# A change to a kernel

A Trainium2 kernel in Tile. Each change is traced through the code before it is run; then its result is given, and at the end why.

## The inputs

From the reference program:

~~~python
D_MODEL = 1024
BATCH = 1
SEQ = 256
DEPTH = 1
HEAD_DIM = 64
RMS_EPS = 1e-6
NEG_INF = -1e30
ATTN_SCALE = HEAD_DIM ** -0.5
POOL_WIDTH = 512
POOL_GROUPS = 4
POOL_GROUP_DIM = POOL_WIDTH // POOL_GROUPS
POOL_WINDOWS = (2, 4, 8, 16)
SWA_Q_HEADS = 8
SWA_KV_HEADS = 2
SWA_GROUP = SWA_Q_HEADS // SWA_KV_HEADS
SWA_WINDOW = 128
SWA_BLOCK = 128
SWA_WIDTH = SWA_Q_HEADS * HEAD_DIM
SWA_KV_WIDTH = SWA_KV_HEADS * HEAD_DIM
MOBA_HEADS = 8
MOBA_BLOCK = 256
MOBA_TOPK = 3
MOBA_Q_CHUNK = 64
MOBA_WIDTH = MOBA_HEADS * HEAD_DIM
N_BRANCH = 3
IN_SIZES = (POOL_WIDTH, POOL_WIDTH,
            SWA_WIDTH, SWA_KV_WIDTH, SWA_KV_WIDTH, SWA_WIDTH,
            MOBA_WIDTH, MOBA_WIDTH, MOBA_WIDTH, MOBA_WIDTH,
            N_BRANCH * D_MODEL)
IN_WIDTH = sum(IN_SIZES)
DEPTH_2 = 2
CHUNK = 64
LEFT_CHUNKS = 8
BAND_CHUNKS = LEFT_CHUNKS + 1
BAND = BAND_CHUNKS * CHUNK
MIX_WIDTH = D_MODEL
RWKV_WIDTH = MIX_WIDTH // 2
ATT_WIDTH = MIX_WIDTH - RWKV_WIDTH
DECAY_LORA = 64
def setup_inputs(seed=0):
    out = dict(first_inputs(seed))
    for name, value in second_inputs(seed + 1).items():
        if name != "x":
            out[name + "_2"] = value
    return out
def setup_inputs(seed=0):
    import zlib
    import numpy as np
    out = dict(_drawn_inputs(seed))
    spreads = {}
    factors = {'sink_logits': 8.0,
     'l0_a0_2': 3.565,
     'l0_k_k_2': 4.249,
     'l0_lnx_b_2': 6.618,
     'l1_pw1_b_2': 6.966,
     'l1_dw_b_2': 3.564,
     'l1_ln_b_2': 7.48,
     'l1_pw2_b_2': 4.721}
    for name, (base, spread) in spreads.items():
        noise = np.random.default_rng([zlib.crc32(name.encode()), seed]).standard_normal(out[name].shape)
        drawn = base * np.exp(spread * noise) if base else spread * noise
        out[name] = __import__('jax').numpy.asarray(drawn.astype(out[name].dtype))
    for name, factor in factors.items():
        out[name] = (out[name] * factor).astype(out[name].dtype)
    return out
~~~

## The kernel

This version passes the check below. Parts that the changes do not touch are left out, as marked.

~~~python
import math
from contextlib import ExitStack
import numpy as np
import concourse.bass as bass
import concourse.tile as tile
from concourse import mybir
from concourse._compat import with_exitstack
F32 = mybir.dt.float32
F32R = mybir.dt.float32r
BF16 = mybir.dt.bfloat16
AF = mybir.ActivationFunctionType
ALU = mybir.AluOpType
AX = mybir.AxisListType
P = 128
S = 256
KT = 8
NEG = -1e30
EXP_HALF = math.exp(-0.5)
IN1_BLOCKS = (
    list(range(18, 22)) + list(range(22, 26)) + list(range(26, 30)) + list(range(8, 12)) + [12, 13]
    + list(range(0, 8)) + list(range(14, 18)) + list(range(30, 34)) + list(range(34, 58))
)
IN2_BLOCKS = [4, 5, 6, 7, 12, 0, 1, 2, 3, 8, 9, 10, 11, 14, 15, 16, 17, 13] + list(range(18, 26))
NQ = 6
NWARM = 12
SWA_PERM = [0, 4, 1, 5, 2, 6, 3, 7]
PK = {}
_PK_FIELDS = [
    ("norm_g", 8), ("final_norm_g", 8), ("pool_scale", 4), ("sink", 8), ("l0_norm_mix", 8), ("mu", 14),
    ("w0", 4), ("a0", 4), ("k_k", 4), ("k_a", 4), ("r_k", 4), ("lnx_w", 4), ("lnx_b", 4),
    ("l0_norm_ffn", 8), ("l1_norm_mix", 8), ("pw1_b", 16), ("dw_b", 8), ("ln_w", 8), ("ln_b", 8),
    ("pw2_b", 8), ("l1_norm_ffn", 8), ("final_norm", 8), ("dw", 248), ("taps", 8 * 4 * NQ),
]
_o = 0
for _n, _w in _PK_FIELDS:
    PK[_n] = (_o, _w)
    _o += _w
NPK = _o
CS = {}
_CS_FIELDS = [
    ("ident", 128), ("bones", 128), ("reset", 256), ("mq", 128), ("mk", 128),
    ("mdT", 64), ("eye64", 64), ("eye16", 256), ("sel", 4), ("hs", 32), ("hb", 128), ("eye32", 32),
]
_o = 0
for _n, _w in _CS_FIELDS:
    CS[_n] = (_o, _w)
    _o += _w
NCS = _o
def _consts():
    p = np.arange(P)[:, None]
    c = np.zeros((P, NCS), np.float32)
    def put(name, value):
        o, w = CS[name]
        c[:, o:o + w] = value
    r = p % 64
    j = np.arange(64)[None, :]
    put("ident", np.eye(P))
    put("bones", p // 64 == np.arange(P)[None, :] // 64)
    put("reset", np.broadcast_to(np.arange(S)[None, :] % 64 != 0, (P, S)))
    upper = r < j
    same = r // 16 == j // 16
    put("mq", np.concatenate([-1.0 * (upper & ~same), 1.0 * (r <= j)], 1))
    put("mk", np.concatenate([1.0 * upper, 1.0 * (r <= j)], 1))
    put("mdT", 1.0 * (upper & same))
    put("eye64", r == j)
    put("eye16", np.eye(16).reshape(1, 256))
    put("eye32", np.arange(32)[None, :] == p % 32)
    put("sel", np.concatenate([p % 2 == 0, p % 2 == 1, p // 32 % 2 == 0, p // 32 % 2 == 1], 1))
    put("hs", np.arange(32)[None, :] == p // 64)
    put("hb", np.arange(P)[None, :] // 64 == p % 32)
    k = np.arange(S)[None, :]
    moba = np.where(k <= 128 + p, 0.0, NEG)
    swa = np.where((k <= 128 + p) & (k > p), 0.0, NEG)
    swa[:, 128:] = moba[:, 128:]
    inv = [np.broadcast_to(1.0 / np.minimum(np.arange(S) + 1, w), (P, S)) for w in (2, 4, 8, 16)]
    early = np.concatenate([moba, swa] + inv, 1).astype(np.float32)
    return c, early
def _blocks(w, blocks):
    k, n = w.shape
    a = w.reshape(k // P, P, n // P, P).transpose(2, 1, 0, 3)
    return a[blocks].reshape(len(blocks), P, -1)
def _chan(v):
    return v.reshape(-1, P).T
def layout(d):
    x = d["x"][0]
    out = {"xT": x.T.reshape(KT, P, S).transpose(1, 0, 2)}
    w_in = d["w_in"][0].copy()
    for base in (1024, 1792):
        w_in[:, base:base + 512] = d["w_in"][0][:, base:base + 512].reshape(1024, 8, 64)[:, SWA_PERM].reshape(1024, 512)
    w_b = d["w_proj_b"][0].reshape(8, 64, 1024)[SWA_PERM].reshape(512, 1024)
    proj = np.concatenate([_blocks(w, list(range(8))).reshape(8, P, 4, P)
                           for w in (d["w_proj_a"][0], w_b, d["w_proj_c"][0])], 2)
    proj = proj.reshape(4, 2, P, 12, P).transpose(0, 2, 1, 3, 4).reshape(4, P, 3, 1024)
    proj = proj.transpose(0, 2, 1, 3).reshape(12, P, 1024)
    wo = _blocks(d["l0_w_out_2"], list(range(8))).reshape(4, 2, P, 2, 4, P)
    wo = wo.transpose(3, 0, 2, 1, 4, 5).reshape(8, P, 1024)
    def down(w):
        a = _blocks(w, list(range(8))).reshape(8, P, 4, 1024)
        return a.transpose(0, 2, 1, 3).reshape(32, P, 1024)
    pw2 = d["l1_pw2_2"]
    tail = _blocks(pw2[512:], list(range(8))).reshape(4, 2, P, 512).transpose(0, 2, 1, 3).reshape(4, P, 1024)
    pw2 = np.concatenate([pw2[:512].reshape(4, P, 1024), tail], 0)
    glu = [b for m in range(8) for b in (m, m + 8)]
    out["wall"] = np.concatenate([
        _blocks(w_in, IN1_BLOCKS), proj, _blocks(d["w_out"][0], list(range(8))),
        _blocks(d["l0_w_in_2"], IN2_BLOCKS), wo,
        _blocks(d["l0_ffn_up_2"], list(range(32))), down(d["l0_ffn_down_2"]),
        _blocks(d["l1_pw1_2"], glu), pw2,
        _blocks(d["l1_ffn_up_2"], list(range(32))), down(d["l1_ffn_down_2"]),
    ], 0)
    pk = np.zeros((P, NPK), np.float32)
    def put(name, value):
        o, w = PK[name]
        pk[:, o:o + w] = value
    put("norm_g", _chan(d["norm_g"][0]))
    put("final_norm_g", _chan(d["final_norm_g"]))
    put("pool_scale", _chan(d["pool_scale"][0]))
    put("sink", np.broadcast_to(d["sink_logits"][0][SWA_PERM], (P, 8)))
    put("l0_norm_mix", _chan(d["l0_norm_mix_2"]))
    put("mu", _chan(d["l0_shift_mu_2"]))
    for n in ("w0", "a0", "k_k", "k_a", "r_k", "lnx_w", "lnx_b", "norm_ffn"):
        name = "l0_norm_ffn" if n == "norm_ffn" else n
        put(name, _chan(d[f"l0_{n}_2"]))
    for n in ("norm_mix", "pw1_b", "dw_b", "ln_w", "ln_b", "pw2_b", "norm_ffn"):
        name = f"l1_{n}" if n.startswith("norm") else n
        put(name, _chan(d[f"l1_{n}_2"]))
    put("final_norm", _chan(d["final_norm_2"]))
    put("dw", d["l1_dw_2"].T.reshape(KT, P, 31).transpose(1, 0, 2).reshape(P, 248))
    t = d["l1_dw_2"][:4 * NQ].reshape(NQ, 4, KT, 4, 32)
    put("taps", t.transpose(1, 4, 2, 0, 3).reshape(P, -1))
    out["pk"] = pk
    out["cst"], out["early"] = _consts()
    out["lora"] = np.concatenate([np.concatenate([d["l0_w2_2"], d["l0_a2_2"]], 0), d["l0_g2_2"]], 1)
    out["poolw"] = d["pool_w"][0].transpose(1, 0, 2).reshape(P, 512)
    rb = d["l0_rel_bias_2"][:, ::-1]
    rb = np.concatenate([np.repeat(rb[:, :1], 127, 1), rb, np.repeat(rb[:, -1:], 128, 1)], 1)
    out["rel"] = np.stack([rb[:, 127 - p:127 - p + S] for p in range(P)])
    return {k: np.ascontiguousarray(v) for k, v in out.items()}
IN_NAMES = ["xT", "wall", "pk", "cst", "early", "poolw", "lora", "rel"]
NUNITS = 264
DEPTH = 3
RAW = 2
class Weights:
    def __init__(self, nc, wall, raw, hl):
        self.nc, self.wall, self.raw, self.hl = nc, wall, raw, hl
        self.rawt = {}
        self.ready = {}
        self.loaded = 0
        self.n = 0
    def load(self, g):
        nc = self.nc
        while self.loaded <= min(g, NUNITS // RAW - 1):
            i = self.loaded
            t = self.raw.tile([P, RAW, 1024], F32, tag="raw", name=f"raw{i}")
            src = self.wall[i * RAW:(i + 1) * RAW].rearrange("g p f -> p g f")
            if i == 0:
                nc.sync.dma_start(t[:, 0, 0:512], src[:, 0, 0:512])
                nc.sync.dma_start(t[:, 0, 512:1024], src[:, 0, 512:1024])
                nc.sync.dma_start(t[:, 1], src[:, 1])
            elif i < 3:
                nc.sync.dma_start(t[:, 0], src[:, 0])
                nc.sync.dma_start(t[:, 1], src[:, 1])
            else:
                nc.sync.dma_start(t, src)
            self.rawt[i] = t
            self.loaded += 1
    def upto(self, u):
        nc = self.nc
        while self.n <= min(u, NUNITS - 1):
            n = self.n
            g, j = divmod(n, RAW)
            self.load(g)
            src = self.rawt[g][:, j, :]
            hi = self.hl.tile([P, 1024], F32R, tag="wh", name=f"wh{n}")
            lo = self.hl.tile([P, 1024], F32R, tag="wl", name=f"wl{n}")
            for a, b in ([(0, 512), (512, 1024)] if n < 2 else [(0, 1024)]):
                nc.scalar.activation(hi[:, a:b], src[:, a:b], AF.Copy)
                nc.vector.tensor_tensor(lo[:, a:b], src[:, a:b], hi.bitcast(F32)[:, a:b], op=ALU.subtract)
            self.ready[n] = (hi, lo)
            self.n += 1
    def get(self, u, ahead=DEPTH):
        self.upto(u + ahead)
        return self.ready.pop(u)
def drain(*gens):
    live = list(gens)
    while live:
        for g in list(live):
            if next(g, "end") == "end":
                live.remove(g)
@with_exitstack
def network(ctx: ExitStack, tc, xT, wall, pk, cst, early, poolw, lora, rel, out):
    nc = tc.nc
    V, A, G, T = nc.vector, nc.scalar, nc.gpsimd, nc.tensor
    keep = ctx.enter_context(tc.tile_pool(name="keep", bufs=1))
    rawp = ctx.enter_context(tc.tile_pool(name="rawp", bufs=3))
    hlp = ctx.enter_context(tc.tile_pool(name="hlp", bufs=DEPTH + 1))
    act = ctx.enter_context(tc.tile_pool(name="act", bufs=1))
    psm = ctx.enter_context(tc.tile_pool(name="psm", bufs=1, space=bass.MemoryType.PSUM))
    uid = [0]
    def nm(s):
        uid[0] += 1
        return f"{s}{uid[0]}"
    def s4(name, dt=F32):
        return act.tile([P, 4, S], dt, tag="s4", bufs=26, name=nm(name))
    def s1w(name):
        return act.tile([P, 288], F32, tag="s1", bufs=18, name=nm(name))
    def s1(name):
        return s1w(name)[:, :S]
    PS = {"mm": 3, "at": 3, "aux": 2}
    def psum(tag, name):
        return psm.tile([P, 512], F32, tag=tag, bufs=PS[tag], name=nm(name))
    def mmps(name):
        return psum("mm", name)[:, :S]
    pkt = keep.tile([P, NPK], F32, name="pkt")
    cs = keep.tile([P, NCS], F32, name="cs")
    xr = keep.tile([P, KT, S], F32, name="xr")
    eps = keep.tile([P, 4], F32, name="eps")
    ones = keep.tile([P, P], F32, name="ones")
    warm2 = keep.tile([P, 1], F32, name="warm2")
    V.memset(eps[:, 0:1], 1e-6)
    V.memset(eps[:, 1:2], 1e-5)
    V.memset(eps[:, 2:3], 64e-5)
    V.memset(eps[:, 3:4], 1e-12)
    W = Weights(nc, wall, rawp, hlp)
    A.activation(warm2, eps[:, 0:1], AF.Sqrt)
    warm = act.tile([P, 512], BF16, tag="s1", bufs=18, name="warm")
    V.memset(warm, 0.0)
    V.memset(ones, 1.0)
    nc.scalar.dma_start(pkt[:, 0:KT], pk[:, 0:KT])
    nc.sync.dma_start(xr[:, 0:2], xT[:, 0:2])
    nc.scalar.dma_start(xr[:, 2:4], xT[:, 2:4])
    W.load(0)
    nc.scalar.dma_start(xr[:, 4:8], xT[:, 4:8])
    W.load(1)
    nc.sync.dma_start(pkt[:, KT:], pk[:, KT:])
    W.load(2)
    nc.sync.dma_start(cs, cst)
    wps = psum("aux", "warm")
    for i in range(NWARM):
        T.matmul(wps, warm[:, :P], warm, start=True, stop=True)
    def par(name, i):
        o, _ = PK[name]
        return pkt[:, o + i:o + i + 1]
    def parw(name):
        o, w = PK[name]
        return pkt[:, o:o + w]
    def con(name):
        o, w = CS[name]
        return cs[:, o:o + w]
    ident = con("ident")
    def mm(ps, l, r, start, stop, **kw):
        T.matmul(ps, l, r, start=start, stop=stop, **kw)
    def split(h, l, src, gain=None):
        if gain is None:
            A.activation(h, src, AF.Copy)
            V.tensor_tensor(l, src, h.bitcast(F32), op=ALU.subtract)
        else:
            A.activation(h, src, AF.Copy, scale=gain)
            V.scalar_tensor_tensor(l, src, gain, h.bitcast(F32), op0=ALU.mult, op1=ALU.subtract)
    class Pair:
        def __init__(self, name, n=KT):
            self.h = [s4(name + "h", F32R) for _ in range(n // 4)]
            self.l = [s4(name + "l", F32R) for _ in range(n // 4)]
        def at(self, k):
            return self.h[k // 4][:, k % 4, :], self.l[k // 4][:, k % 4, :]
        def put(self, k, src, gain=None):
            h, l = self.at(k)
            split(h, l, src, gain)
    def tiles(ps, w, off, pair, kts, first, last, **kw):
        hi, lo = w
        for i, kt in enumerate(kts):
            wh = hi[:, (off + i) * P:(off + i + 1) * P]
            wl = lo[:, (off + i) * P:(off + i + 1) * P]
            xh, xl = pair.at(kt)
            st = first and i == 0
            sp = last and i == len(kts) - 1
            mm(ps, wh, xh, st, False, **kw)
            mm(ps, wh, xl, False, False, **kw)
            mm(ps, wl, xh, False, sp, **kw)
    class Norm:
        def __init__(self, eng=None):
            self.acc = None
            self.eng = eng or V
        def add(self, src, gain=None):
            g = 1.0 if gain is None else gain
            if self.acc is None:
                self.acc = s1("acc")
                A.activation(self.acc, src, AF.Square, scale=g)
            else:
                sq = s1("sq")
                A.activation(sq, src, AF.Square, scale=g)
                self.eng.tensor_tensor(self.acc, self.acc, sq, op=ALU.add)
        def total(self):
            ps = psum("aux", "ss")[:, :S]
            mm(ps, ones, self.acc, True, True)
            return ps
    last_sd = [None]
    def rsq(src, scale, epsi, name):
        sd = s1("sd")
        last_sd[0] = A.activation(sd, src, AF.Sqrt, scale=scale, bias=eps[:, epsi:epsi + 1]).ins
        R = s1(name)
        V.reciprocal(R, sd)
        return R
    def rsq_wide(parts, scale, epsi):
        ss = psum("aux", "ss")[:, 0:2]
        for b in range(2):
            for i, src in enumerate(parts):
                mm(ss[:, b:b + 1], src[:, b * P:(b + 1) * P], ones[:, 0:1], b == 0 and i == 0, i == len(parts) - 1,
                   skip_group_check=True)
        st = act.tile([P, 8], F32, tag="st", bufs=6, name=nm("st"))
        last_sd[0] = A.activation(st[:, 0:2], ss, AF.Sqrt, scale=scale, bias=eps[:, epsi:epsi + 1]).ins
        V.reciprocal(st[:, 2:4], st[:, 0:2])
        R = psum("aux", "R")[:, :S]
        for b in range(2):
            mm(R[:, b * P:(b + 1) * P], st[:, 2 + b:3 + b].to_broadcast([P, P]), ident, b == 0, True, skip_group_check=True)
        return R
    unit = [0]
    def nextw(ahead=DEPTH):
        unit[0] += 1
        return W.get(unit[0] - 1, ahead)
    def lin_steps(pair, done):
        ps = mmps("lin")
        w = nextw()
        for k in range(8):
            tiles(ps, (w[0][:, k * P:], w[1][:, k * P:]), 0, pair, [k], k == 0, k == 7)
            if k == 7:
                done(ps)
            yield
    def lin8(pair, tag="mm", ahead=DEPTH):
        ps = psum(tag, "lin")[:, :S]
        tiles(ps, nextw(ahead), 0, pair, range(8), True, True)
        return ps
    def evac(dst, pair, R, tag="mm"):
        V.tensor_tensor(dst, lin8(pair, tag), R, op=ALU.mult)
    def tokens(dst, src, n):
        for b in range(2):
            ps = psum("aux", "tok")
            for i in range(n):
                T.transpose(ps[:, i * P:(i + 1) * P], src[:, i, b * P:(b + 1) * P], ident)
            A.activation(dst[:, b, :n * P], ps[:, :n * P], AF.Copy)
    last_exp = [None]
    class Head:
        def __init__(self, q, k, vt, vo, e, mask, po, sink=None, done=None):
            self.__dict__.update(q=q, k=k, vt=vt, vo=vo, e=e, mask=mask, po=po, sink=sink, done=done)
            self.rows = slice(64 * e, 64 * e + 64)
        def scores(self):
            q, k, mask, sink, rows = self.q, self.k, self.mask, self.sink, self.rows
            ps = psum("at", "sc")
            mm(ps[:, 0:256], q[rows, 128:256], k[rows, :], True, True)
            mm(ps[:, 256:384], q[rows, 0:128], k[rows, 0:128], True, True)
            sm = act.tile([P, 384], F32, tag="sm", bufs=4, name=nm("sm"))
            st = act.tile([P, 8], F32, tag="st", bufs=6, name=nm("st"))
            init = NEG if sink is None else sink
            V.tensor_tensor_reduce(sm[:, 0:256], ps[:, 0:256], mask, scale=0.125, scalar=init,
                                   op0=ALU.add, op1=ALU.max, accum_out=st[:, 0:1])
            V.tensor_tensor_reduce(sm[:, 256:384], ps[:, 256:384], mask[:, 128:256], scale=0.125, scalar=init,
                                   op0=ALU.add, op1=ALU.max, accum_out=st[:, 1:2])
            V.tensor_scalar(st[:, 2:4], st[:, 0:2], -1.0, None, op0=ALU.mult)
# ... lines 359 to 367 left out
        def flip(self):
            pt = psum("at", "pt")
            for i in range(3):
                T.transpose(pt[:, i * P:(i + 1) * P], self.sm[:, i * P:(i + 1) * P], ident)
            self.pT = act.tile([P, 384], F32, tag="pT", bufs=3, name=nm("pT"))
            A.activation(self.pT, pt[:, 0:384], AF.Copy)
        def values(self):
            vt, pT, rows = self.vt, self.pT, self.rows
            vo = slice(self.vo, self.vo + 64)
            po = self.po()
            mm(po[rows, 128:256], vt[:, 0, vo], pT[:, 0:128], True, False)
            mm(po[rows, 128:256], vt[:, 1, vo], pT[:, 128:256], False, True)
            mm(po[rows, 0:128], vt[:, 0, vo], pT[:, 256:384], True, True)
            if self.done:
                self.done(po)
    def heads(specs, lag=1):
        hs = []
        n = len(specs)
        for i in range(n + lag + 1):
# ... lines 387 to 392 left out
            if i < n:
                hs.append(specs[i]())
                hs[i].scores()
                yield
    def pairs(q, k, vt, dst, kslot, vslot, mask, sink=None, lag=1, tag="at"):
        specs = []
        for pr in range(4):
            box = []
            def po(box=box):
                if not box:
                    box.append(psum(tag, "po"))
                return box[0]
            for e in range(2):
                def done(p, pr=pr):
                    A.activation(dst[:, pr, :], p[:, :S], AF.Copy)
                def make(pr=pr, e=e, po=po, done=done if e else None):
                    return Head(q[:, pr, :], k[:, kslot(pr), :], vt, vslot(pr, e), e, mask(pr, e), po,
                                sink=sink(pr, e) if sink else None, done=done)
# ... lines 411 to 419 left out
    cq, ck, cv = s4("cq"), s4("ck"), s4("cv")
    with tc.manual_schedule(engines={mybir.EngineType.PE}):
        first = [lin8(x1, t, 0) for t in ("mm", "mm")]
        first.append(lin8(x1, "mm", 1))
        sq = [s4("sq"), s4("sq")]
        for i in range(2):
            A.activation(sq[i], xr[:, 4 * i:4 * i + 4], AF.Square)
        V.tensor_tensor(sq[0], sq[0], sq[1], op=ALU.add)
# ... lines 428 to 453 left out
    def step(gen):
        for _ in range(3):
            next(gen, None)
# ... lines 457 to 477 left out
        src = ax[g][:, :16 + S]
# ... lines 479 to 491 left out
    for _ in swa:
# ... lines 493 to 515 left out
    g12 = keep.tile([P, KT], F32, name="g12")
    omu = keep.tile([P, 14], F32, name="omu")
    oma = keep.tile([P, 4], F32, name="oma")
# ... lines 519 to 553 left out
    RR = rsq(nb.total(), 1.0 / 1024, 3, "RR")
    Ra = s1("Ra")
    A.activation(Ra, na.total(), AF.Sqrt, scale=1.0 / 1024, bias=eps[:, 0:1])
# ... lines 557 to 562 left out
    def shifted(dst, block, ps):
        u, d = s1("sh"), s1w("dif")
        G.memset(d[:, 0:1], 0.0)
        V.tensor_tensor(u, ps, RR, op=ALU.mult)
        A.activation(d[:, 1:S + 1], u, AF.Copy, scale=par("mu", block))
        def rest():
            V.scalar_tensor_tensor(dst, u, omu[:, block:block + 1], d[:, 0:S], op0=ALU.mult, op1=ALU.add)
        return rest
# ... lines 571 to 575 left out
        sq = s1("sq")
        A.activation(sq, rk_[:, pr, :], AF.Square, scale=par("k_k", pr))
        mm(pn[32 * pr:32 * pr + 32, :], con("hs"), sq, True, True, tile_position=(0, 32 * pr))
# ... lines 579 to 598 left out
        mm(ps, con("hb")[q, :], rn[q, :], True, True, tile_position=(32 * pr, 0))
# ... lines 600 to 602 left out
    V.tensor_tensor(sw, cum, sw, op=ALU.subtract)
    A.activation(ei, cum, AF.Exp, scale=EXP_HALF)
    A.activation(sw, sw, AF.Exp, scale=-EXP_HALF)
    A.activation(cum, cum, AF.Exp, scale=-EXP_HALF)
# ... lines 607 to 609 left out
    def ara(pr):
        return ar[pr // 2].rearrange("p (a b) s -> p a b s", a=2)[:, pr % 2]
    for pr in range(4):
        V.tensor_tensor(ara(pr)[:, 0, :], kk[:, pr, :], sw[:, pr, :], op=ALU.mult)
    V.tensor_tensor(kk, kk, ag, op=ALU.mult)
    V.tensor_tensor(kk, kk, ei, op=ALU.mult)
    for pr in range(4):
        V.tensor_tensor(ara(pr)[:, 1, :], rr_[:, pr, :], cum[:, pr, :], op=ALU.mult)
    ends = keep.tile([P, 4, 4], F32, name="ends")
    V.tensor_copy(ends, cum.rearrange("p a (n t) -> p n a t", n=4)[:, :, :, 63])
    be, ka = kk, ei
    def half(e):
        return slice(64 * e, 64 * e + 64)
    def each():
        for pr in range(4):
            for e in range(2):
                yield pr, e, half(e)
    halves = (half(0), half(1))
    def b4(m, w):
        return m[:, None, :].to_broadcast([P, 4, w])
    def v64(t):
        return t.rearrange("p (a b) -> p a b", a=4)
    eye = con("eye64")
    turn = [0]
    def sps(name):
        turn[0] += 1
        return psum(("aux", "at")[turn[0] % 2], name)
    def stage(l, r, name, tag=None):
        ps = (psum(tag, name) if tag else sps(name))[:, :S]
        for pr, e, rows in each():
            mm(ps[rows, pr * 64:pr * 64 + 64], l(rows, pr), r(rows, pr), True, True)
        return ps
    def flat(t):
        return lambda rows, pr: t[rows, pr * 64:pr * 64 + 64]
    def plain(ps, name, eng="a"):
        t = s1(name)
        if eng == "a":
            A.activation(t, ps, AF.Copy)
        else:
            V.tensor_copy(t, ps)
        return t
    def plus_eye(ps, name):
        t = s1(name)
        V.tensor_tensor(v64(t), v64(ps), b4(eye, 64), op=ALU.add)
        return t
# ... lines 655 to 657 left out
    def QB(n):
        return qbs[n // 2][:, n % 2]
    def QK(n):
        return qks[n // 2][:, n % 2]
    def turn64(dst, src, r):
        if r.start == 0:
            T.transpose(dst, src, ident[r, r])
        else:
            mm(dst, src, ident[r, r], True, True)
    def chunk_tokens(dst, src, name):
        for n2 in range(2):
            ps = psum("at", name)
            for c in range(2):
                for pr, e, r in each():
                    n = n2 * 2 + c
                    turn64(ps[r, c * S + pr * 64:c * S + pr * 64 + 64], src[r, pr, n * 64:(n + 1) * 64], r)
            A.activation(dst[:, 2 * n2:2 * n2 + 2, :], ps.rearrange("p (a b) -> p a b", a=2), AF.Copy)
# ... lines 675 to 680 left out
        V.tensor_copy(X, con("eye16"))
# ... lines 682 to 690 left out
        so, _ = CS["sel"]
# ... lines 692 to 707 left out
    def kappas():
        for n in range(4):
            tk = slice(n * 64, (n + 1) * 64)
            pk_ = psum("mm", "pk")
            for pr, e, r in each():
                mm(pk_[r, pr * P:(pr + 1) * P], ka[r, pr, tk], ara(pr)[r, :, tk], True, True)
                if pr == 1 and e == 1:
                    yield
            V.tensor_tensor(QK(n).rearrange("p a b c -> p a (b c)"), pk_.rearrange("p (a b) -> p a b", a=4),
                            b4(con("mk"), P), op=ALU.mult)
            yield
    def keys():
        for i in range(4):
            yield from lin_steps(x2, lambda ps: V.tensor_tensor(ak[:, i, :], ps, RR, op=ALU.mult))
    def fill():
        gens = [keys(), kappas()]
        for _ in range(8):
# ... lines 725 to 747 left out
    def more(n):
        for _ in range(n):
            next(filler, None)
    for pr in range(4):
        A.activation(ag[:, pr, :], ag[:, pr, :], AF.Identity, scale=par("k_a", pr), bias=oma[:, pr:pr + 1])
    V.tensor_tensor(rk_, rk_, ag, op=ALU.mult)
    with tc.manual_schedule(engines={mybir.EngineType.PE}):
# ... lines 755 to 771 left out
            V.tensor_tensor(v64(t), pbv[:, :, 0:64], b4(con("mdT"), 64), op=ALU.mult)
# ... lines 773 to 777 left out
        def on(k):
            for _ in range(k):
                next(steps, None)
        on(8)
        V.tensor_tensor(ei, rk_, ei, op=ALU.mult)
# ... lines 783 to 797 left out
    gs = act.tile([P, 48], F32, tag="gs", bufs=1, name=nm("gs"))
# ... lines 799 to 801 left out
    def output(n):
        tk = slice(n * 64, (n + 1) * 64)
        py = psum("aux", "py")[:, :S]
        for pr in range(4):
            c = slice(pr * 64, pr * 64 + 64)
            for r in halves:
                mm(py[r, c], QK(n)[r, pr, 1, :], vt[r, n, c], True, False)
            if n:
                for r in halves:
                    mm(py[r, c], ara(pr)[r, 1, tk], Ss[n][r, c], False, False)
            for r in halves:
                mm(py[r, c], QB(n)[r, pr, 1, :], us[n][r, c], False, True)
            if pr % 2 == 1:
                more(1)
        g0, g1 = gs[:, n * 4:n * 4 + 4], gs[:, 16 + n * 4:20 + n * 4]
        V.reduce_sum(g0, v64(py), axis=AX.X)
        V.tensor_scalar(g0, g0, 1.0 / 64, None, op0=ALU.mult)
        yd, ysq = s1("yd"), s1("ysq")
        V.tensor_tensor(v64(yd), v64(py), g0[:, :, None].to_broadcast([P, 4, 64]), op=ALU.subtract)
        A.activation(ysq, yd, AF.Square)
        V.reduce_sum(g1, v64(ysq), axis=AX.X)
        last_sqrt[0] = A.activation(g1, g1, AF.Sqrt, scale=1.0 / 64, bias=eps[:, 2:3]).ins
        g2 = gs[:, 32 + n * 4:36 + n * 4]
        V.reciprocal(g2, g1)
        V.tensor_tensor(v64(yd), v64(yd), g2[:, :, None].to_broadcast([P, 4, 64]), op=ALU.mult)
        yds.append(yd)
    def finish(n):
        tk = slice(n * 64, (n + 1) * 64)
        pyT = psum("aux", "pyT")[:, :S]
        for pr, e, r in each():
            turn64(pyT[r, pr * 64:pr * 64 + 64], yds[n][r, pr * 64:pr * 64 + 64], r)
        yo = s1("yo")
        V.tensor_tensor(v64(yo), v64(pyT), parw("lnx_w")[:, :, None].to_broadcast([P, 4, 64]), op=ALU.mult)
        V.tensor_tensor(v64(yo), v64(yo), bon[:, :, tk], op=ALU.add)
        V.tensor_tensor(v64(yo), v64(yo), gg[:, :, tk], op=ALU.mult)
        A.activation(yw.h[0][:, :, tk], v64(yo), AF.Copy)
        V.tensor_tensor(yw.l[0][:, :, tk], v64(yo), yw.h[0].bitcast(F32)[:, :, tk], op=ALU.subtract)
    with tc.manual_schedule(engines={mybir.EngineType.PE}):
        ee, eet, eeti, e2i, wf = ({} for _ in range(5))
        NT = s4("nT")
# ... lines 842 to 855 left out
        for n in range(4):
            A.activation(NT[:, n, :], stage(flat(wf[n]), flat(x0t[:, n, :]), "nt"), AF.Copy, scale=-1.0)
            more(2)
        Ss, us = [None], []
        for n in range(4):
            tk = slice(n * 64, (n + 1) * 64)
            ST = Ss[n]
            pz = psum("at", "pz")[:, :S]
            for pr in range(4):
                c = slice(pr * 64, pr * 64 + 64)
                for r in halves:
                    mm(pz[r, c], QK(n)[r, pr, 0, :], vt[r, n, c], True, ST is None)
                if ST is not None:
                    for r in halves:
                        mm(pz[r, c], ara(pr)[r, 0, tk], ST[r, c], False, True)
            zz = plain(pz, "zz", "v")
            more(2)
            uu = plain(stage(flat(NT[:, n, :]), flat(zz), "uu", "at"), "uu", "v")
            us.append(uu)
            more(2)
            if n < 3:
                pS = psum("at", "pS")[:, :S]
                for pr in range(4):
                    c = slice(pr * 64, pr * 64 + 64)
                    for r in halves:
                        mm(pS[r, c], kat[r, n, c], vt[r, n, c], True, False)
                    for r in halves:
                        mm(pS[r, c], bet[r, n, c], uu[r, c], False, True)
                sn = s1("sn")
                prev = pS
                if ST is not None:
                    V.tensor_tensor(sn, pS, ST, op=ALU.add)
                    prev = sn
                V.tensor_tensor(v64(sn), v64(prev), ends[:, n, :, None].to_broadcast([P, 4, 64]), op=ALU.mult)
                Ss.append(sn)
                output(n)
                if n:
# ... lines 893 to 897 left out
    finish(3)
    V.reciprocal(Ra, Ra)
    for i in range(2):
        G.tensor_scalar(relw[i], relw[i], 8.0, None, op0=ALU.mult)
        G.memset(relw[i][0:64, :, 192:256], NEG)
    avt = s4("avt").rearrange("p (b c) s -> p b (c s)", b=2)
    oa = s4("oa")
    for m in range(KT):
        V.scalar_tensor_tensor(xr[:, m, :], xr[:, m, :], par("final_norm_g", m), Ra, op0=ALU.mult, op1=ALU.mult)
    def wo_steps():
        for m in range(KT):
            ps = mmps("wo")
            if m % 2 == 0:
                w = nextw()
            for k in range(4):
                i = (m % 2) * 4 + k
                tiles(ps, (w[0][:, i * P:], w[1][:, i * P:]), 0, yw, [k], k == 0, k == 3)
                if k == 3:
                    V.tensor_tensor(xr[:, m, :], ps, xr[:, m, :], op=ALU.add)
                yield
    wos = wo_steps()
    with tc.issue_after(last_sqrt[0]), tc.manual_schedule(engines={mybir.EngineType.PE}):
        tokens(avt, av, 4)
        for i, _ in enumerate(pairs(aq, ak, avt, oa, lambda pr: pr, lambda pr, e: pr * 128 + e * 64,
                                    lambda pr, e: relw[(2 * pr + e) // 4][:, (2 * pr + e) % 4, :], lag=2, tag="aux")):
            for _ in range((0, 6, 1)[i] if i < 3 else (2, 1, 1)[i % 3]):
                next(wos, None)
        for _ in wos:
# ... lines 926 to 929 left out
    x3 = Pair("x3")
    for m in range(KT):
        ps = mmps("wo")
        if m % 2 == 0:
            w3 = nextw()
        tiles(ps, w3, (m % 2) * 4, yw, range(4, 8), True, True)
        V.tensor_tensor(xr[:, m, :], ps, xr[:, m, :], op=ALU.add)
        x3.put(m, xr[:, m, :], par("l0_norm_ffn", m))
        n3.add(xr[:, m, :])
    def ffn(pair, norm, after):
        sd = Pair("sd", 32)
        R2 = None
        for f in range(32):
            ps = lin8(pair)
            r = s1("r")
            A.activation(r, ps, AF.Relu)
            sq = s1("s")
            V.tensor_tensor(sq, r, r, op=ALU.mult)
            h, l = sd.at(f)
            A.activation(h, r, AF.Square)
            V.tensor_tensor(l, sq, h.bitcast(F32), op=ALU.subtract)
            if f == 1:
                R = rsq(norm.total(), 1.0 / 1024, 0, "Rf")
                R2 = s1("R2")
                V.tensor_tensor(R2, R, R, op=ALU.mult)
        for m in range(KT):
            ps = mmps("dn")
            for q in range(4):
                tiles(ps, nextw(), 0, sd, range(q * 8, q * 8 + 8), q == 0, q == 3)
            t = s1("t")
            V.tensor_tensor(t, ps, R2, op=ALU.mult)
            V.tensor_tensor(xr[:, m, :], xr[:, m, :], t, op=ALU.add)
            after(m)
    n4 = Norm()
    x4 = Pair("x4")
    def after0(m):
        x4.put(m, xr[:, m, :], par("l1_norm_mix", m))
        n4.add(xr[:, m, :])
    ffn(x3, n3, after0)
    pmean = psum("aux", "pmean")[:, :S]
    cvt_ = [s4("cv"), s4("cv")]
    NPE = 4 * NQ
    turns = 0
    def dwc(m, t):
        o = PK["dw"][0] + m * 31 + t
        return pkt[:, o:o + 1]
    ahead = [lin8(x4), lin8(x4)]
    R4 = rsq(n4.total(), 1.0 / 1024, 0, "R4")
    for m in range(KT):
        pa, pg = ahead
        at, gt = s1("at"), s1("gt")
        V.tensor_tensor(gt, pg, R4, op=ALU.mult)
        V.tensor_tensor(at, pa, R4, op=ALU.mult)
        A.activation(gt, gt, AF.Sigmoid, bias=par("pw1_b", 8 + m))
        u = s1w("u")
        G.memset(u[:, 0:30], 0.0)
        V.scalar_tensor_tensor(u[:, 30:286], at, par("pw1_b", m), gt, op0=ALU.add, op1=ALU.mult)
        Sd = s4("S").rearrange("p a s -> p (a s)")[:, :NQ * P].rearrange("p (n c) -> p n c", c=32)
        V.tensor_tensor(Sd, con("eye32")[:, None, :].to_broadcast([P, 4 * NQ, 32]),
                        parw("taps")[:, m * 4 * NQ:(m + 1) * 4 * NQ, None].to_broadcast([P, 4 * NQ, 32]), op=ALU.mult)
        wide = S + 4 * NQ - 4
        Gs = []
        for g in range(4):
            t = s1w("G")
            Gs.append(t)
            for j in range(4):
                a, z = t[32 * j:32 * j + 32, :wide], u[32 * g:32 * g + 32, j:j + wide]
                turns += 1
                if turns % 8 == 0 or m == KT - 1 and turns % 2 == 0:
                    V.tensor_copy(a, z)
                else:
                    A.activation(a, z, AF.Copy)
        if m < KT - 1:
            ahead = [lin8(x4, "mm"), lin8(x4, "mm")]
        pc = psum("at", "pc")[:, :S]
        c0 = cvt_[m // 4][:, m % 4, :]
        for q in range(NQ):
            for g in range(4):
                r = slice(32 * g, 32 * g + 32)
                mm(pc[r, :], Sd[:, 4 * q + g, :], Gs[g][:, 4 * q:4 * q + S], q == 0, q == NQ - 1,
                   tile_position=(0, 32 * g))
        V.tensor_scalar(c0, u[:, NPE:NPE + S], dwc(m, NPE), par("dw_b", m), op0=ALU.mult, op1=ALU.add)
        for i in range(NPE + 1, 31):
            V.scalar_tensor_tensor(c0, u[:, i:i + S], dwc(m, i), c0, op0=ALU.mult, op1=ALU.add)
        V.tensor_tensor(c0, c0, pc, op=ALU.add)
        mm(pmean, ones, c0, m == 0, m == KT - 1)
    mean = s1("mean")
    A.activation(mean, pmean, AF.Copy, scale=1.0 / 1024)
    sqs = [s4("sq"), s4("sq")]
    for i in range(4):
        c2 = cvt_[i // 2][:, 2 * (i % 2):2 * (i % 2) + 2, :]
        s2 = sqs[i // 2][:, 2 * (i % 2):2 * (i % 2) + 2, :]
        V.tensor_tensor(c2, c2, mean[:, None, :].to_broadcast([P, 2, S]), op=ALU.subtract)
        A.activation(s2, c2, AF.Square)
    for i in range(2):
        V.tensor_tensor(sqs[i][:, 0:2, :], sqs[i][:, 0:2, :], sqs[i][:, 2:4, :], op=ALU.add)
    V.tensor_tensor(sqs[0][:, 0:2, :], sqs[0][:, 0:2, :], sqs[1][:, 0:2, :], op=ALU.add)
    pv = psum("aux", "pv")[:, :S]
    for i in range(2):
        mm(pv, ones, sqs[0][:, i, :], i == 0, i == 1)
    RL = rsq(pv, 1.0 / 1024, 1, "RL")
    with tc.issue_after(last_sd[0]):
        A.activation(act.tile([P, 8], F32, tag="st", bufs=6, name=nm("st"))[:, 0:1], eps[:, 0:1], AF.Silu)
    cp = Pair("cp")
    for m in range(KT):
        c0 = cvt_[m // 4][:, m % 4, :]
        V.tensor_tensor(c0, c0, RL, op=ALU.mult)
        A.activation(c0, c0, AF.Silu, scale=par("ln_w", m), bias=par("ln_b", m))
        cp.put(m, c0)
    n5 = Norm()
    x5 = Pair("x5")
    banks = [psum(t, "pw2") for t in ("at", "at", "at", "mm")]
    def region(m):
        return banks[m // 2][:, (m % 2) * S:(m % 2) * S + S]
    for k in range(4):
        w = nextw()
        for m in range(KT):
            tiles(region(m), (w[0][:, m * P:(m + 1) * P], w[1][:, m * P:(m + 1) * P]), 0, cp, [k],
                  k == 0 and m % 2 == 0, False, skip_group_check=True)
    for m in range(KT):
        if m % 2 == 0:
            w3 = nextw()
        tiles(region(m), w3, (m % 2) * 4, cp, range(4, 8), False, True, skip_group_check=True)
        if m % 2 == 1:
            for j in (m - 1, m):
                V.scalar_tensor_tensor(xr[:, j, :], region(j), par("pw2_b", j), xr[:, j, :], op0=ALU.add, op1=ALU.add)
                x5.put(j, xr[:, j, :], par("l1_norm_ffn", j))
                n5.add(xr[:, j, :])
    n6 = Norm()
    ys = [s4("y") for _ in range(2)]
    squares = []
    def after1(m):
        V.tensor_scalar(ys[m // 4][:, m % 4, :], xr[:, m, :], par("final_norm", m), None, op0=ALU.mult)
        if m < KT - 1:
            n6.add(xr[:, m, :])
        else:
            squares.append(s1("sq"))
            A.activation(squares[0], xr[:, m, :], AF.Square)
    ffn(x5, n5, after1)
    R6 = rsq_wide([n6.acc] + squares, 1.0 / 1024, 0)
    for i in range(4):
        y = ys[i // 2][:, 2 * (i % 2):2 * (i % 2) + 2, :]
        V.tensor_tensor(y, y, R6[:, None, :].to_broadcast([P, 2, S]), op=ALU.mult)
        nc.sync.dma_start(out[:, 2 * i:2 * i + 2], y)
def kernel(**inputs):
    import concourse.bacc as _bacc
    import concourse.tile as _tile
    from concourse.bass_utils import run_bass_kernel_spmd as _run
    laid = layout({k: np.asarray(v) for k, v in inputs.items()})
    nc = _bacc.Bacc("TRN2", target_bir_lowering=False, num_devices=1)
    arrays, args = {}, []
    for name in IN_NAMES:
        a = laid[name]
        arrays[f"in_{name}_dram"] = a
        args.append(nc.dram_tensor(f"in_{name}_dram", a.shape, mybir.dt.from_np(a.dtype), kind="ExternalInput").ap())
    args.append(nc.dram_tensor("out_0_dram", (P, KT, S), F32, kind="ExternalOutput").ap())
    with _tile.TileContext(nc) as tc:
        network(tc, *args)
    r = _run(nc, [arrays], core_ids=[0])
    got = r.results[0]["out_0_dram"]
    return np.ascontiguousarray(got.transpose(1, 0, 2).reshape(KT * P, S).T)[None]
~~~

## The check

Each version is built for the chip and then run in the instruction-level simulator with its race detector on. The run must end, and the outputs must be finite and agree with the reference within bounds. A version can fail by a data race, a semaphore race, a deadlock, NaN or inf, wrong values, a read of memory that it has not written, or a refusal by the build. The simulator fills memory that was never written with NaN and refuses most reads of bytes that still belong to an earlier tile. Tile gives a tile its slot at its first write; tiles of one tag take their slots in the order in which the code first writes them, while other ready work may be reordered; a deadlock over slots is found when the kernel is built.

## Change 1, to the kernel above

~~~diff
--- before.py
+++ after.py
@@ -29,7 +29,7 @@
     ("norm_g", 8), ("final_norm_g", 8), ("pool_scale", 4), ("sink", 8), ("l0_norm_mix", 8), ("mu", 14),
     ("w0", 4), ("a0", 4), ("k_k", 4), ("k_a", 4), ("r_k", 4), ("lnx_w", 4), ("lnx_b", 4),
     ("l0_norm_ffn", 8), ("l1_norm_mix", 8), ("pw1_b", 16), ("dw_b", 8), ("ln_w", 8), ("ln_b", 8),
-    ("pw2_b", 8), ("l1_norm_ffn", 8), ("final_norm", 8), ("dw", 248), ("taps", 8 * 4 * NQ),
+    ("pw2_b", 8), ("l1_norm_ffn", 8), ("final_norm", 8), ("dw", 248),
 ]
 _o = 0
 for _n, _w in _PK_FIELDS:
@@ -39,7 +39,7 @@
 CS = {}
 _CS_FIELDS = [
     ("ident", 128), ("bones", 128), ("reset", 256), ("mq", 128), ("mk", 128),
-    ("mdT", 64), ("eye64", 64), ("eye16", 256), ("sel", 4), ("hs", 32), ("hb", 128), ("eye32", 32),
+    ("mdT", 64), ("eye64", 64), ("eye16", 256), ("sel", 4), ("hs", 32), ("hb", 128),
 ]
 _o = 0
 for _n, _w in _CS_FIELDS:
@@ -64,7 +64,6 @@
     put("mdT", 1.0 * (upper & same))
     put("eye64", r == j)
     put("eye16", np.eye(16).reshape(1, 256))
-    put("eye32", np.arange(32)[None, :] == p % 32)
     put("sel", np.concatenate([p % 2 == 0, p % 2 == 1, p // 32 % 2 == 0, p // 32 % 2 == 1], 1))
     put("hs", np.arange(32)[None, :] == p // 64)
     put("hb", np.arange(P)[None, :] // 64 == p % 32)
@@ -127,7 +126,10 @@
     put("final_norm", _chan(d["final_norm_2"]))
     put("dw", d["l1_dw_2"].T.reshape(KT, P, 31).transpose(1, 0, 2).reshape(P, 248))
     t = d["l1_dw_2"][:4 * NQ].reshape(NQ, 4, KT, 4, 32)
-    put("taps", t.transpose(1, 4, 2, 0, 3).reshape(P, -1))
+    diag = np.zeros((4, 32, KT, NQ, 4, 32), np.float32)
+    for c in range(32):
+        diag[:, c, :, :, :, c] = t[..., c].transpose(1, 2, 0, 3)
+    out["taps"] = diag.reshape(P, KT, -1)
     out["pk"] = pk
     out["cst"], out["early"] = _consts()
     out["lora"] = np.concatenate([np.concatenate([d["l0_w2_2"], d["l0_a2_2"]], 0), d["l0_g2_2"]], 1)
@@ -136,7 +138,7 @@
     rb = np.concatenate([np.repeat(rb[:, :1], 127, 1), rb, np.repeat(rb[:, -1:], 128, 1)], 1)
     out["rel"] = np.stack([rb[:, 127 - p:127 - p + S] for p in range(P)])
     return {k: np.ascontiguousarray(v) for k, v in out.items()}
-IN_NAMES = ["xT", "wall", "pk", "cst", "early", "poolw", "lora", "rel"]
+IN_NAMES = ["xT", "wall", "pk", "cst", "early", "poolw", "lora", "rel", "taps"]
 NUNITS = 264
 DEPTH = 3
 RAW = 2
@@ -188,7 +190,7 @@
             if next(g, "end") == "end":
                 live.remove(g)
 @with_exitstack
-def network(ctx: ExitStack, tc, xT, wall, pk, cst, early, poolw, lora, rel, out):
+def network(ctx: ExitStack, tc, xT, wall, pk, cst, early, poolw, lora, rel, taps, out):
     nc = tc.nc
     V, A, G, T = nc.vector, nc.scalar, nc.gpsimd, nc.tensor
     keep = ctx.enter_context(tc.tile_pool(name="keep", bufs=1))
@@ -966,74 +968,128 @@
         x4.put(m, xr[:, m, :], par("l1_norm_mix", m))
         n4.add(xr[:, m, :])
     ffn(x3, n3, after0)
-    pmean = psum("aux", "pmean")[:, :S]
-    cvt_ = [s4("cv"), s4("cv")]
+    psf = psum("aux", "half")[:, :S]
+    cs_ = [s4("cv"), s4("cv")]
     NPE = 4 * NQ
     turns = 0
+    def conv(m):
+        return cs_[m // 4][:, m % 4, :]
     def dwc(m, t):
         o = PK["dw"][0] + m * 31 + t
         return pkt[:, o:o + 1]
-    ahead = [lin8(x4), lin8(x4)]
-    R4 = rsq(n4.total(), 1.0 / 1024, 0, "R4")
-    for m in range(KT):
-        pa, pg = ahead
-        at, gt = s1("at"), s1("gt")
-        V.tensor_tensor(gt, pg, R4, op=ALU.mult)
-        V.tensor_tensor(at, pa, R4, op=ALU.mult)
-        A.activation(gt, gt, AF.Sigmoid, bias=par("pw1_b", 8 + m))
-        u = s1w("u")
-        G.memset(u[:, 0:30], 0.0)
-        V.scalar_tensor_tensor(u[:, 30:286], at, par("pw1_b", m), gt, op0=ALU.add, op1=ALU.mult)
-        Sd = s4("S").rearrange("p a s -> p (a s)")[:, :NQ * P].rearrange("p (n c) -> p n c", c=32)
-        V.tensor_tensor(Sd, con("eye32")[:, None, :].to_broadcast([P, 4 * NQ, 32]),
-                        parw("taps")[:, m * 4 * NQ:(m + 1) * 4 * NQ, None].to_broadcast([P, 4 * NQ, 32]), op=ALU.mult)
-        wide = S + 4 * NQ - 4
-        Gs = []
-        for g in range(4):
-            t = s1w("G")
-            Gs.append(t)
-            for j in range(4):
-                a, z = t[32 * j:32 * j + 32, :wide], u[32 * g:32 * g + 32, j:j + wide]
-                turns += 1
-                if turns % 8 == 0 or m == KT - 1 and turns % 2 == 0:
-                    V.tensor_copy(a, z)
-                else:
-                    A.activation(a, z, AF.Copy)
-        if m < KT - 1:
-            ahead = [lin8(x4, "mm"), lin8(x4, "mm")]
-        pc = psum("at", "pc")[:, :S]
-        c0 = cvt_[m // 4][:, m % 4, :]
-        for q in range(NQ):
+    Sd = {}
+    def load_taps(m):
+        t = s4("S").rearrange("p a s -> p (a s)")[:, :NQ * P]
+        nc.sync.dma_start(t, taps[:, m])
+        Sd[m] = t.rearrange("p (n c) -> p n c", c=32)
+    load_taps(0)
+    load_taps(1)
+    sums = [None]
+    first_sum = [True]
+    def token_sums(col, src):
+        if sums[0] is None:
+            sums[0] = psum("aux", "sums")[:, 0:4]
+        for b in range(2):
+            mm(sums[0][:, col + b:col + b + 1], src[:, b * P:(b + 1) * P], ones[:, 0:1], first_sum[0], False,
+               skip_group_check=True)
+            first_sum[0] = False
+    origin = keep.tile([P, S], F32, name="origin")
+    sq2 = s4("sq")
+    def centre(i):
+        c2 = cs_[i // 2][:, 2 * (i % 2):2 * (i % 2) + 2, :]
+        if i < 2:
+            V.tensor_tensor(c2, c2, origin[:, None, :].to_broadcast([P, 2, S]), op=ALU.subtract)
+        if i == 0:
+            A.activation(sq2[:, 0:2, :], c2, AF.Square)
+        else:
+            A.activation(sq2[:, 2:4, :], c2, AF.Square)
+            V.tensor_tensor(sq2[:, 0:2, :], sq2[:, 0:2, :], sq2[:, 2:4, :], op=ALU.add)
+    with tc.manual_schedule(engines={mybir.EngineType.PE}):
+        ahead = [lin8(x4), lin8(x4)]
+        R4 = rsq(n4.total(), 1.0 / 1024, 0, "R4")
+        for m in range(KT):
+            pa, pg = ahead
+            at, gt = s1("at"), s1("gt")
+            V.tensor_tensor(gt, pg, R4, op=ALU.mult)
+            V.tensor_tensor(at, pa, R4, op=ALU.mult)
+            A.activation(gt, gt, AF.Sigmoid, bias=par("pw1_b", 8 + m))
+            u = s1w("u")
+            G.memset(u[:, 0:30], 0.0)
+            V.scalar_tensor_tensor(u[:, 30:286], at, par("pw1_b", m), gt, op0=ALU.add, op1=ALU.mult)
+            wide = S + 4 * NQ - 4
+            Gs = []
             for g in range(4):
-                r = slice(32 * g, 32 * g + 32)
-                mm(pc[r, :], Sd[:, 4 * q + g, :], Gs[g][:, 4 * q:4 * q + S], q == 0, q == NQ - 1,
-                   tile_position=(0, 32 * g))
-        V.tensor_scalar(c0, u[:, NPE:NPE + S], dwc(m, NPE), par("dw_b", m), op0=ALU.mult, op1=ALU.add)
-        for i in range(NPE + 1, 31):
-            V.scalar_tensor_tensor(c0, u[:, i:i + S], dwc(m, i), c0, op0=ALU.mult, op1=ALU.add)
-        V.tensor_tensor(c0, c0, pc, op=ALU.add)
-        mm(pmean, ones, c0, m == 0, m == KT - 1)
-    mean = s1("mean")
-    A.activation(mean, pmean, AF.Copy, scale=1.0 / 1024)
-    sqs = [s4("sq"), s4("sq")]
-    for i in range(4):
-        c2 = cvt_[i // 2][:, 2 * (i % 2):2 * (i % 2) + 2, :]
-        s2 = sqs[i // 2][:, 2 * (i % 2):2 * (i % 2) + 2, :]
-        V.tensor_tensor(c2, c2, mean[:, None, :].to_broadcast([P, 2, S]), op=ALU.subtract)
-        A.activation(s2, c2, AF.Square)
-    for i in range(2):
-        V.tensor_tensor(sqs[i][:, 0:2, :], sqs[i][:, 0:2, :], sqs[i][:, 2:4, :], op=ALU.add)
-    V.tensor_tensor(sqs[0][:, 0:2, :], sqs[0][:, 0:2, :], sqs[1][:, 0:2, :], op=ALU.add)
-    pv = psum("aux", "pv")[:, :S]
-    for i in range(2):
-        mm(pv, ones, sqs[0][:, i, :], i == 0, i == 1)
-    RL = rsq(pv, 1.0 / 1024, 1, "RL")
-    with tc.issue_after(last_sd[0]):
-        A.activation(act.tile([P, 8], F32, tag="st", bufs=6, name=nm("st"))[:, 0:1], eps[:, 0:1], AF.Silu)
+                t = s1w("G")
+                Gs.append(t)
+                for j in range(4):
+                    a, z = t[32 * j:32 * j + 32, :wide], u[32 * g:32 * g + 32, j:j + wide]
+                    turns += 1
+                    if turns % 8 == 0 or m == KT - 1 and turns % 2 == 0:
+                        V.tensor_copy(a, z)
+                    else:
+                        A.activation(a, z, AF.Copy)
+            c0 = conv(m)
+            A.activation(c0, u[:, NPE:NPE + S], AF.Identity, scale=dwc(m, NPE), bias=par("dw_b", m))
+            for i in range(NPE + 1, 31):
+                V.scalar_tensor_tensor(c0, u[:, i:i + S], dwc(m, i), c0, op0=ALU.mult, op1=ALU.add)
+            if m < KT - 1:
+                ahead = [lin8(x4, "mm"), lin8(x4, "mm")]
+            if 1 <= m <= 4:
+                mm(psf, ones, conv(m - 1), m == 1, m == 4)
+                if m == 4:
+                    A.activation(origin, psf, AF.Copy, scale=1.0 / 512)
+            elif m >= 5:
+                token_sums(0, conv(m - 1))
+            if m == 5:
+                centre(0)
+            if m == 6:
+                centre(1)
+            if m == KT - 1:
+                centre(2)
+                sq = s1("sq")
+                A.activation(sq, conv(6), AF.Square)
+                for i in range(2):
+                    token_sums(2, sq2[:, i, :])
+                token_sums(2, sq)
+            if m >= 4:
+                V.tensor_tensor(c0, c0, origin, op=ALU.subtract)
+            pc = psum("at", "pc")[:, :S]
+            for q in range(NQ):
+                for g in range(4):
+                    r = slice(32 * g, 32 * g + 32)
+                    mm(pc[r, :], Sd[m][:, 4 * q + g, :], Gs[g][:, 4 * q:4 * q + S], q == 0, q == NQ - 1,
+                       tile_position=(0, 32 * g))
+            if m < KT - 2:
+                load_taps(m + 2)
+            V.tensor_tensor(c0, c0, pc, op=ALU.add)
+        busy = psum("at", "busy")[:, :S]
+        def idle(n):
+            for _ in range(n):
+                mm(busy, x4.h[0][:, 0, :P], x4.h[0][:, 0, :], True, True)
+        idle(6)
+        sq = s1("sq")
+        A.activation(sq, conv(7), AF.Square)
+        token_sums(0, conv(7))
+        token_sums(2, sq)
+        st = act.tile([P, 8], F32, tag="st", bufs=6, name=nm("st"))
+        A.activation(st[:, 0:2], sums[0][:, 0:2], AF.Square, scale=1.0 / 1024)
+        V.scalar_tensor_tensor(st[:, 2:4], sums[0][:, 2:4], 1.0 / 1024, st[:, 0:2], op0=ALU.mult, op1=ALU.subtract)
+        sd = A.activation(st[:, 2:4], st[:, 2:4], AF.Sqrt, bias=eps[:, 1:2]).ins
+        with tc.issue_after(sd):
+            A.activation(act.tile([P, 8], F32, tag="st", bufs=6, name=nm("st"))[:, 0:1], eps[:, 0:1], AF.Silu)
+        V.reciprocal(st[:, 4:6], st[:, 2:4])
+        V.scalar_tensor_tensor(st[:, 6:8], sums[0][:, 0:2], -1.0 / 1024, st[:, 4:6], op0=ALU.mult, op1=ALU.mult)
+        idle(8)
+        RL = psum("aux", "RL").rearrange("p (a s) -> p a s", a=2)
+        for i in range(4):
+            mm(RL[:, i // 2, (i % 2) * P:(i % 2 + 1) * P], st[:, 4 + i:5 + i].to_broadcast([P, P]), ident, i == 0, i == 3,
+               skip_group_check=True)
+        idle(16)
     cp = Pair("cp")
     for m in range(KT):
-        c0 = cvt_[m // 4][:, m % 4, :]
-        V.tensor_tensor(c0, c0, RL, op=ALU.mult)
+        c0 = conv(m)
+        V.tensor_tensor(c0, c0, RL[:, 0, :], op=ALU.mult)
+        V.tensor_tensor(c0, c0, RL[:, 1, :], op=ALU.add)
         A.activation(c0, c0, AF.Silu, scale=par("ln_w", m), bias=par("ln_b", m))
         cp.put(m, c0)
     n5 = Norm()
~~~

### Trace

1. The diff, hunk by hunk.
   - `_PK_FIELDS` loses `taps` (192 columns) and `_CS_FIELDS` loses `eye32` (32 columns, last field); the `put` of each goes too.
   - `layout` builds `diag`, giving `out["taps"]` of shape (128, 8, 768). `IN_NAMES` and `network` gain `taps`.
   - `Sd` comes by DMA into tag `s4`, two tiles ahead.
   - `pmean`, `sqs`, `pv` and `rsq(pv…)` go. In come `psf`, `sums` and `RL` (tag `aux`), `origin` (pool `keep`), `sq2` (`s4`) and `busy` (`at`).
   - The loop moves under a manual PE schedule. The tap-24 product moves to ScalarE.
   - The normalisation becomes a multiply by `RL[:, 0, :]` plus an add of `RL[:, 1, :]`.

2. Does `diag` equal the old `Sd`? `t` has axes (q, j, m, g, c). `t[..., c].transpose(1, 2, 0, 3)` has axes (j, m, q, g), shape (4, 8, 6, 4). The target `diag[:, c, :, :, :, c]` has the same shape. Row 32j+c holds its tap at column (4q+g)*32+c and zeros elsewhere. The old product put `eye32[p%32==c]` times the tap in the same place, and `rearrange("p (n c) -> p n c", c=32)` has n = 4q+g. Equal. The argument order is also consistent: `taps` is last in `IN_NAMES`, and `out` is appended after it.

3. Space. Net growth is `origin` 1024 B − 768 B − 128 B = 128 B per partition. Visible total after, with 32 B rounding:
   - `s4` 106496, `s1` 20736, raw 24576, hi/lo 32768, `sm` 6144, `pT` 4608, `st` 192, `gs` 192: 195712.
   - keep: `pkt` 406*4=1624→1632, `cs` 1316*4=5264→5280, `xr` 8192, `ones` 512, small tiles 256, `origin` 1024: 16896.
   - Total 212608 B, against about 212,800 B (about 208 KiB).
   
   The visible tiles leave about 200 B. Left-out lines may hold other small tiles, so this stays a small open risk. No visible line exceeds the space.

4. `s4` slots. At the end of the first `ffn`, `sd` (16) and x4 (4) make 20 of 26. `load_taps(0)` and `load_taps(1)` fit in the other six. `cs_` is first written at m=0, after `sd` is dying. Later, counted in code order, x4 4, `cs_` 2, S at most 3 and `sq2` 1 make 10. `load_taps(m + 2)` comes after the matmuls on `Sd[m]` and ends with m=5 loading 7, so all eight indices are loaded before use. The DMA fills all 768 columns that the 24 blocks of 32 read. No unwritten byte is read.

5. Can the sync queue jam, with a tap load waiting for a slot ahead of a weight load? A tap load needs a slot whose earlier owner precedes it in code, and those readers need only weights loaded earlier in code. No cycle.

6. PE order. Iteration m issues `lin8` twice for m+1, then the statistics of `conv(m - 1)`, then `pc` of m. `conv(m-1)` needs `pc` of m-1, already earlier on PE. `lin8` for m+1 needs `mm` slots (3): one is free, and the other is freed by VectorE's reads of `pa`, `pg` of m, which need only R4. R4 comes from `n4.total()` ahead of the loop. At m=7, `token_sums(2, sq2…)` waits on `centre(2)`, which needs conv(4) and conv(5), done at m=4 and m=5. No wait points forward.

7. `aux` has two slots. First writes in order: `ss` for R4, `psf` (m=1), `sums` (m=5), `RL`. `sums` takes the slot of `ss`, released by the Sqrt read. `RL` takes that of `psf`, last read by the `origin` activation at m=4. The early `psum("aux", "half")` call holds nothing until its first write. `busy` and `pc` share `at` (3), and nothing needs a fourth.

8. `s1` at m=7: R4, `u`, `at`, `gt`, four G and `sq` make 9 of 18; `pc` of 7 comes later on PE than the matmul reading `sq`, but `sq` does not need a slot held by G of m=7. Closed.

9. Written-bits in `sums`. The first matmul has start=True on column 0 and clears the bank's bits, as the Trainium skill's PSUM page states for `first_mm`. Column 1 comes next with start=False, finds its bit clear and overwrites. Columns 2 and 3 do the same at m=7, while columns 0 and 1 accumulate on set bits. No second start occurs, since `first_sum[0] = False` follows at once. `RL` has start only at i=0, and its four disjoint column ranges overwrite. `psf` starts at m=1 and adds at 2, 3 and 4.

10. Does the missing stop on `sums` matter? The PSUM page says `last_mm` has no observable effect on hardware, and the calls carry `skip_group_check=True`. A builder complaint about an open group is not shown by any line.

11. Arithmetic of the mean. `psf` sums conv 0..3 over 512 channels, and `scale=1.0 / 512` gives `origin`. `centre(0)` and `centre(1)` subtract it from blocks 0..3, whose centred sum is then zero up to rounding. Blocks 4..7 subtract it in the loop before `pc` is added. Column 0/1 gets conv 4, 5, 6 (m=5, 6, 7) and conv 7 after the loop. That is the whole centred sum, to be divided by 1024.

12. Squares: `centre(0)` writes slots 0:2 for blocks 0, 1; `centre(1)` adds 2, 3; `centre(2)` adds 4, 5 without a second subtraction (`if i < 2`). `sq` carries 6, then 7. All eight are counted once. `psf` reads conv 0 and 1 before `centre(0)` alters them, and Tile orders that write after the reads.

13. Statistics: `st[:, 0:2]` = mean², `st[:, 2:4]` = E[x²] − mean², Sqrt with `eps[:, 1:2]` = 1e-5 (the old index 1), reciprocal into 4:6, −mean·rstd into 6:8. Each VectorE instruction has at most one PSUM input. The broadcast against `ident` returns token n's value in column n on every row: i=0,1 rstd for both token halves, i=2,3 the shift. Result: (x−origin)·rstd − mean·rstd, the same LayerNorm. Subtracting nearly the true mean first keeps cancellation small.

14. `Identity` with `scale=dwc(m, NPE)` and `bias=par("dw_b", m)` takes [P,1] operands as the ScalarE page allows and equals the old multiply-add. `idle` reads x4.h[0], fully written by `put` and kept live by those reads. It writes a bank that nobody reads, with start each time. Same-engine writes land in issue order on TensorE.

15. `issue_after(sd)` holds an instruction on the same engine as `sd` that reads only `eps`; no cycle. `sums` is read by ScalarE and VectorE on one bank, which Tile serialises, and no PE write to it follows.

16. Weighing. No certain fault was found. The riskiest new access is the read of `sums` after interleaved column groups; `first_sum[0] = False` closes it, so that no second clear occurs. The residue is the narrow SBUF margin and the never-closed group. The forecast is a pass.

Verdict before the run: it passes the check (chance of passing: 87 in 100).

### Result

The version passed the check.

## Why change 1 passed

A near version read memory that it had not written, or went out of bounds:

~~~text
RuntimeError: Attempt to read data for sbuf tensor origin_7828 (id: 858) accessed memory that's uninitialized
~~~

From that version to this one:

~~~diff
--- before.py
+++ after.py
@@ -1033,6 +1033,4 @@
             for i in range(NPE + 1, 31):
                 V.scalar_tensor_tensor(c0, u[:, i:i + S], dwc(m, i), c0, op0=ALU.mult, op1=ALU.add)
-            if m >= 4:
-                V.tensor_tensor(c0, c0, origin, op=ALU.subtract)
             if m < KT - 1:
                 ahead = [lin8(x4, "mm"), lin8(x4, "mm")]
@@ -1054,4 +1052,6 @@
                     token_sums(2, sq2[:, i, :])
                 token_sums(2, sq)
+            if m >= 4:
+                V.tensor_tensor(c0, c0, origin, op=ALU.subtract)
             pc = psum("at", "pc")[:, :S]
             for q in range(NQ):
~~~

The tightest place is m = 4, where `origin` is both first written and first read. `mm(psf, ones, conv(m - 1), m == 1, m == 4)` adds conv(0) to conv(3) at m = 1 to 4. Then `A.activation(origin, psf, AF.Copy, scale=1.0 / 512)` writes all 256 columns. The first reader is `V.tensor_tensor(c0, c0, origin, op=ALU.subtract)` under `if m >= 4:`. In this version it stands below the activation in the same pass, so Tile sees a write followed by a read and makes VectorE wait. `centre(0)` and `centre(1)` read it only at m = 5 and 6.

The near version put that subtraction straight after the tap loop, above the `psf` block. At m = 4 the read was traced before any write of `origin`, so there was no earlier write to wait for. The message names `origin` as uninitialized, which fits that move, the only differing lines. The deciding rule follows from the code and message: a read depends only on writes traced before it.

The later place costs nothing in value: conv(4) to conv(7) are still centred before `pc` is added, and inside the loop the statistics read no block later than conv(m - 1), already complete. What the near version would give on a chip is not run.

The trace in hindsight. Steps 9 to 13 carry the pass: one clear for `sums`, every block centred once, every square counted once, and the same LayerNorm result. Step 11 quotes `scale=1.0 / 512` and says blocks 4..7 subtract `origin`, but never sets its write at m = 4 before its read at m = 4; the last step names `sums` as the riskiest access instead. So the line that really decides was not tested. Step 3 recounts to 212608 B, about 200 B under the limit, with left-out lines unseen. The result settles, for builder and simulator, that the space suffices and that the `sums` group without a stop is accepted.

To carry over. When a loop fills a running value in one pass and uses it from that same pass on, check in that first pass that the write stands above the read in the code, since Tile orders a read only after writes already traced.
